# A change to a kernel

A Trainium2 kernel in raw Bass. Each change is traced through the code before it is run; then its result is given, and at the end why.

## The inputs

From the reference program:

~~~python
D_MODEL = 2048
BATCH = 1
SEQ = 256
DEPTH = 1
CHUNK = 64
Q_BLOCK = 128
FOX_HEADS = 8
FOX_HEAD_DIM = 128
FOX_WIDTH = FOX_HEADS * FOX_HEAD_DIM
HG_HEADS = 8
HG_KEY_DIM = 128
HG_VAL_DIM = 128
HG_KW = HG_HEADS * HG_KEY_DIM
HG_VW = HG_HEADS * HG_VAL_DIM
PEER_HEADS = 8
PEER_NKEYS = 128
PEER_EXPERTS = PEER_NKEYS * PEER_NKEYS
PEER_DKEY = 256
PEER_HALF = PEER_DKEY // 2
PEER_TOPK = 16
PEER_TOK_BLOCK = 128
EPS = 1e-6
SPLIT_SIZES = (FOX_WIDTH, FOX_WIDTH, FOX_WIDTH, FOX_HEADS,
               HG_KW, HG_KW, HG_VW, HG_VW,
               D_MODEL, D_MODEL)
N_IN = sum(SPLIT_SIZES)
kernel_name = "fox_hgrn2_peer_gated_hybrid"
_drawn_inputs = setup_inputs
def setup_inputs(seed: int = 0) -> dict:
    key = jax.random.key(seed)
    ks = jax.random.split(key, 16)
    f32 = jnp.float32
    nrm = lambda k, shape, s: (jax.random.normal(k, shape, f32) * s)
    return {
        "x": nrm(ks[0], (BATCH, SEQ, D_MODEL), 1.0),
        "norm1_g": 1.0 + nrm(ks[1], (DEPTH, D_MODEL), 0.02),
        "w_in": nrm(ks[2], (DEPTH, D_MODEL, N_IN), D_MODEL ** -0.5),
        "fox_f_bias": 2.0 + nrm(ks[3], (DEPTH, FOX_HEADS), 0.1),
        "hg_lb_logits": nrm(ks[4], (DEPTH + 1, HG_KW), 0.1),
        "hg_norm_g": 1.0 + nrm(ks[5], (DEPTH, HG_VW), 0.02),
        "w_a_up": nrm(ks[6], (DEPTH, FOX_WIDTH, D_MODEL), FOX_WIDTH ** -0.5),
        "w_b_up": nrm(ks[7], (DEPTH, HG_VW, D_MODEL), HG_VW ** -0.5),
        "w_o": nrm(ks[8], (DEPTH, D_MODEL, D_MODEL), D_MODEL ** -0.5),
        "norm2_g": 1.0 + nrm(ks[9], (DEPTH, D_MODEL), 0.02),
        "peer_wq": nrm(ks[10], (DEPTH, D_MODEL, PEER_HEADS * PEER_DKEY), D_MODEL ** -0.5),
        "peer_keys": nrm(ks[11], (DEPTH, PEER_HEADS, 2, PEER_NKEYS, PEER_HALF), PEER_HALF ** -0.5),
        "peer_u": nrm(ks[12], (DEPTH, PEER_EXPERTS, D_MODEL), D_MODEL ** -0.5),
        "peer_v": nrm(ks[13], (DEPTH, PEER_EXPERTS, D_MODEL), (PEER_HEADS * PEER_TOPK) ** -0.5),
        "norm_f_g": 1.0 + nrm(ks[14], (D_MODEL,), 0.02),
    }
def setup_inputs(seed=0):
    import zlib
    import numpy as np
    out = dict(_drawn_inputs(seed))
    spreads = {}
    factors = {'norm1_g': 4.518,
     'fox_f_bias': 3.882,
     'hg_lb_logits': 8.0,
     'hg_norm_g': 21.357,
     'norm2_g': 64.0,
     'norm_f_g': 7.763}
    for name, (base, spread) in spreads.items():
        noise = np.random.default_rng([zlib.crc32(name.encode()), seed]).standard_normal(out[name].shape)
        drawn = base * np.exp(spread * noise) if base else spread * noise
        out[name] = __import__('jax').numpy.asarray(drawn.astype(out[name].dtype))
    for name, factor in factors.items():
        out[name] = (out[name] * factor).astype(out[name].dtype)
    return out
~~~

## The kernel

This version passes the check below. Parts that the changes do not touch are left out, as marked.

~~~python
import numpy as np
import concourse.bass as bass
from concourse import mybir
from contextlib import ExitStack
P = 128
S = 256
NT = S // P
D = 2048
KD = D // P
H = 8
HW = H * P
GW = 512
# ... lines 13 to 15 left out
TOPK = 16
NSEL = H * TOPK
# ... lines 18 to 23 left out
G_HQF, G_HIG, G_FQK, G_FV, G_GA, G_AUP, G_GB, G_WO, G_WQ, G_END = 0, 4, 8, 12, 14, 18, 22, 30, 34, 38
# ... lines 25 to 27 left out
    return (HW if narrow else D) // P // UK
UNIT0 = [sum(units_of(i) for i in range(g)) for g in range(G_END + 1)]
# ... lines 30 to 45 stand in the diff
    uses = [("vectors", 0)] + [(f"h{n}", n % 2) for n in range(4)]
    for lv in range(MASKED):
# ... lines 48 to 50 left out
    for pair in range(4):
# ... lines 52 to 60 left out
def use_number(name):
    half, count = half_of(name), 0
    for other, h in USES:
# ... lines 64 to 69 stand in the diff
class Chain:
    def __init__(self, engine, sem):
        self.engine, self.sem, self.n, self.turn = engine, sem, 0, 0
    def link(self, instruction):
        self.n += 1
        instruction.then_inc(self.sem, 1)
        self.engine.wait_ge(self.sem, self.n + self.turn)
    def enter(self, i, links):
        self.turn, self.start, self.links = i * links, self.n, links
    def leave(self, turns):
        assert self.n - self.start == self.links, (self.n - self.start, self.links)
        self.n, self.turn = self.start + self.links * turns, 0
def build(nc, x, norm1_g, w_in, fox_f_bias, hg_lb_logits, hg_norm_g, w_a_up, w_b_up, w_o, norm2_g,
          peer_wq, peer_keys, peer_u, v_gather, v_dense, norm_f_g, out):
    fp32, u32, f32r = mybir.dt.float32, mybir.dt.uint32, mybir.dt.float32r
    ALU, ACT, AX = mybir.AluOpType, mybir.ActivationFunctionType, mybir.AxisListType
    ds = bass.ds
# ... lines 87 to 94 left out
    u_rows = peer_u.rearrange("l e d -> (l e) d")
    ctx = ExitStack()
    with ctx:
        def sb(name, shape, dt=fp32):
            return ctx.enter_context(nc.sbuf_tensor(name, shape, dt))
        def sem(name):
            return ctx.enter_context(nc.semaphore(name))
# ... lines 102 to 105 left out
        wff = sb("wff", [P, KD, H])
        wff_hi, wff_lo = sb("wff_hi", [P, KD, H], f32r), sb("wff_lo", [P, KD, H], f32r)
        ff_bias = sb("ff_bias", [H, 1])
        c_tok = sb("c_tok", [P, NT, H])
        lb = sb("lb", [P, 4, H])
# ... lines 111 to 119 stand in the diff
        def at(name, kib, shape, dt=fp32):
            return nc.alloc_sbuf_tensor_at(name, [P, *shape], dt, offset=arena_at + int(kib * 1024))
        X = at("X", 0, [NT, D])
        hT_hi = at("hT_hi", 16, [KD, S], f32r)
        hT_lo = at("hT_lo", 32, [KD, S], f32r)
        raw = at("raw", 48, [2, UK, GW])
        w_hi = at("w_hi", 64, [2, UK, GW], f32r)
        w_lo = at("w_lo", 80, [2, UK, GW], f32r)
        slots = at("slots", 32, [SLOTS, D])
        scores = at("scores", 16, [NT, 16, P])
        Z1 = at("Z1", 96, [16 * S])
        h2T_hi = at("h2T_hi", 96, [KD, S], f32r)
        N1 = at("N1", 112, [NT, D])
        ob_hi = at("ob_hi", 112, [H, S], f32r)
        ob_lo = at("ob_lo", 120, [H, S], f32r)
        Z2 = at("Z2", 128, [16 * S])
        h2T_lo = at("h2T_lo", 128, [KD, S], f32r)
        ya_hi = at("ya_hi", 128, [H, S], f32r)
# ... lines 138 to 140 left out
        T2 = at("T2", 168, [16 * S])
        A2 = at("A2", 184, [3 * HW])
        masks = at("masks", 196, [LEVELS, P])
        weight_of1 = at("weight_of1", 32, [P, P])
        weight_of = [[at(f"weight_of0_{q}", kib, [P // PIECES, P]) for q, kib in enumerate((16, 128, 144, 168))],
# ... lines 146 to 149 left out
        gain_f = at("gain_f", 16, [D])
        starts = [at(f"starts{n}", kib, [CW]) for n, kib in enumerate((123, 125.5, 195, 197.5, 165.5))]
        ff_room = at("ff_room", 200, [2 * KB])
        room = [0]
        def carve(name, *shape, dt=fp32):
# ... lines 155 to 161 stand in the diff
        spot = [0]
        def spare(name, *shape, dt=fp32):
# ... lines 164 to 166 left out
        topv, topf, topi = spare("topv", 16, TOPK), spare("topf", 16, TOPK), spare("topi", 16, TOPK, dt=u32)
        best = spare("best", NT, NSEL)
        expert = at("expert", 200, [NT, NSEL], u32)
        bpos, bposf, rest = spare("bpos", 3, NSEL, dt=u32), spare("bposf", 3, NSEL), spare("rest", 2 * P)
        ij = spare("ij", NT, 2, NSEL)
# ... lines 172 to 182 left out
        level = [T2[:, 0:8 * S], T2[:, 8 * S:16 * S]]
        hg_gain = T2[:, 0:HW]
        prob = T2[:, 2 * HW:2 * HW + 2 * 384].rearrange("p (a s) -> p a s", a=2)
        probT = T2[:, 3 * HW:3 * HW + 2 * 384].rearrange("p (a s) -> p a s", a=2)
        squares = T2[:, 0:4 * GW].rearrange("p (a n) -> p a n", n=GW)
        gain2 = T1[:, 0:D]
        cand, hot = T2[:, 0:2 * S], T2[:, 2 * S:4 * S]
        attn = A2[:, 0:2 * HW].rearrange("p (u s) -> p u s", s=P)
        attn_across = A2[:, 2 * HW:3 * HW].rearrange("p (h s) -> p h s", s=P)
        yaT = A2[:, 0:2 * HW].rearrange("p (h s) -> p h s", h=H)
        keys_sb = A2[:, 0:2 * HW].rearrange("p (u d) -> p u d", d=P)
        ff = T2[0:H, 0:4 * S].rearrange("p (n s) -> p n s", s=S)
        neg_c = ff_room[0:H, 0:S]
        iota_p = ff_room[:, S:S + P]
        acc = ctx.enter_context(nc.psum_tensor("acc", [P, 2, 2 * GW], fp32))
        scr = ctx.enter_context(nc.psum_tensor("scr", [P, 2, 2 * GW], fp32))
# ... lines 199 to 201 left out
        unit_done, group_done = sem("unit_done"), sem("group_done")
        acc_free = [sem("acc_free0"), sem("acc_free1")]
        scr_ready = [sem("scr_ready0"), sem("scr_ready1")]
        scr_free = [sem("scr_free0"), sem("scr_free1")]
        consts_ready, pool_step, dve_step = sem("consts_ready"), sem("pool_step"), sem("dve_step")
        squared, mean_ready, root_ready, normed = sem("squared"), sem("mean_ready"), sem("root_ready"), sem("normed")
        r_ready, h2_ready = sem("r_ready"), sem("h2_ready")
# ... lines 209 to 222 left out
        ga_ready, gb_ready, gb_used = sem("ga_ready"), sem("gb_ready"), sem("gb_used")
        merged_hi, merged_split = sem("merged_hi"), sem("merged_split")
        keys_in, gain2_in, gain_f_in, keys_copied, q_copied = sem("keys_in"), sem("gain2_in"), sem("gain_f_in"), sem("keys_copied"), sem("q_copied")
        h_used = sem("h_used")
        shifted, gate_exp, expert_ready = sem("shifted"), sem("gate_exp"), sem("expert_ready")
# ... lines 228 to 237 stand in the diff
        e_hi_ready, e_ready, v_hi_ready, v_ready, v_used = (
            sem("e_hi_ready"), sem("e_ready"), sem("v_hi_ready"), sem("v_ready"), sem("v_used"))
# ... lines 240 to 242 left out
        def _(sp):
# ... lines 244 to 247 left out
            def load(src, cols, m, u, wait=True):
                if wait:
                    sp.wait_ge(lo_ready, u - 1)
                    sp.sem_inc(granted_w, 1)
                sp.dma_start(raw[:, m % 2, :, :], src[:, m * UK:(m + 1) * UK, cols]).then_inc(raw_landed[m % 2], 16)
# ... lines 253 to 257 left out
            for m in range(4):
                load(w_in_d, slice(COL_HQ, COL_HQ + GW), m, m, wait=m >= 2)
            sp.dma_start(wff[:, :, :], w_in_d[:, :, COL_FF:COL_FF + H]).then_inc(small_in, 16)
# ... lines 261 to 292 left out
        def _(pool):
            g = nc.gpsimd
            steps = Chain(pool, pool_step)
# ... lines 296 to 323 left out
            for lv in range(LEVELS):
# ... lines 325 to 331 left out
                if lv < LEVELS - 2:
                    last = g.tensor_tensor(e_up, b_up, ref, ALU.subtract)
# ... lines 334 to 338 left out
                           ).then_inc(hg_gain_in, 16)
            pool.wait_ge(ya_split, 2)
# ... lines 341 to 376 stand in the diff
                    pool.wait_ge(v_used, 2 * P // PIECES)
                    pool.dma_start(gain_f[:, :], norm_f_g.rearrange("(l f) -> l f", l=1).partition_broadcast(P)
                                   .rearrange("q l f -> q (l f)")).then_inc(gain_f_in, 16)
                if s == CRING - 1:
                    pool.wait_ge(scattered, 2 + NT * P // SC)
                if s >= CRING:
                    pool.wait_ge(x_added, s - CRING + 1)
                pool.sem_inc(granted, 1)
# ... lines 385 to 388 left out
        def _(act):
            a = nc.scalar
            def hi(g, m, i=0, per=0):
# ... lines 392 to 395 left out
                a.activation(w_hi[:, m % 2, :, :], raw[:, m % 2, :, :], ACT.Copy).then_inc(hi_ready, 1)
# ... lines 397 to 400 left out
            a.activation(N1[:, 1, :], X[:, 1, :], ACT.Square, accum_out=stat[:, 0, 1:2]).then_inc(squared, 1)
# ... lines 402 to 404 left out
            def split_hi(name, to, ready):
                half = half_of(name)
                act.wait_ge(scr_ready[half], use_number(name))
                a.activation(to, scr[:, half, :].rearrange("p (k s) -> p k s", k=to.shape[1]),
                             ACT.Copy).then_inc(ready, 1)
# ... lines 410 to 463 left out
            def exps(pair):
                for n in range(4 * pair, 4 * pair + 4):
# ... lines 466 to 469 left out
                    a.activation(p, p, ACT.Exp, bias=fstat[:, 0, n:n + 1],
                                 accum_out=fstat[:, 1, n:n + 1]).then_inc(exp_ready, 1)
# ... lines 472 to 524 left out
            def square_x(n):
                act.wait_ge(normed, 4 + n + 1)
                for t in range(NT):
                    done = 1 + NT * n + t
                    act.wait_ge(squared, done)
                    a.activation(squares[:, done % 4, :], X[:, t, n * GW:(n + 1) * GW], ACT.Square,
                                 accum_out=stat[:, 5, 4 * t + n:4 * t + n + 1]).then_inc(squared, 1)
# ... lines 532 to 546 left out
            for t in range(NT):
                a.activation(N1[:, t, :], N1[:, t, :], ACT.Copy, scale=stat[:, 3, t:t + 1]).then_inc(h2_ready, 1)
            hi(G_WQ + 1, 2)
            hi(G_WQ + 1, 3)
# ... lines 551 to 602 stand in the diff
                    act.wait_ge(v_used, 4 * pair - 4)
                q, at0 = 2 * pair // (P // PIECES), 2 * pair % (P // PIECES)
                for t in range(NT):
                    last = a.activation(e_hi[:, pair % 2, t, :],
                                        weight_of[t][q][:, at0:at0 + 2, :].rearrange("p a s -> p (a s)"), ACT.Copy)
                last.then_inc(e_hi_ready, 1)
            high_e(0)
            for n in range(BLOCKS):
# ... lines 611 to 613 left out
                a.activation(v_hi[:, n % 2, :], v_raw[n % RAWS][:, :], ACT.Copy).then_inc(v_hi_ready, 1)
# ... lines 615 to 617 left out
            for n in range(NT):
                act.wait_ge(y_summed, n + 1)
                a.activation(junk, X[:, n, :], ACT.Square, accum_out=stat[:, 0, n:n + 1]).then_inc(squared, 1)
# ... lines 621 to 624 left out
        def _(dve):
# ... lines 626 to 632 stand in the diff
            def lo(g, m):
# ... lines 634 to 639 left out
            def inverse_root(n, width, count):
                m, root, r, s = (stat[:, k, 0:n] for k in (1, 2, 3, 4))
                v.tensor_scalar(m, stat[:, 0, 0:n], 1.0 / width, EPS, ALU.mult, ALU.add).then_inc(mean_ready, 1)
# ... lines 643 to 648 left out
            def lo_h(n, second=False):
                half = scratch(f"h2{n}" if second else f"h{n}")
                done, to_hi, to_lo = (4 + n + 1, h2T_hi, h2T_lo) if second else (n + 1, hT_hi, hT_lo)
                dve.wait_ge(h_hi_ready, done)
# ... lines 653 to 655 left out
                dve.wait_ge(h_ready, done)
                dve.sem_inc(scr_free[half], 1)
            half = scratch("vectors")
            link(v.tensor_copy(vecT[:, :], scr[:, half, 0:16]))
            dve.sem_inc(scr_free[half], 1)
# ... lines 661 to 686 left out
            def copy_group(g, to):
                dve.wait_ge(group_done, g + 1)
                src = acc[:, g % 2, :]
                if len(to.shape) == 3:
                    src = src.rearrange("p (t n) -> p t n", t=NT)
# ... lines 692 to 903 left out
            def times_ya(n):
                dve.wait_ge(group_done, G_AUP + n + 1)
                dve.wait_ge(ga_ready, n + 1)
                part = T1[:, n * 2 * GW:(n + 1) * 2 * GW]
# ... lines 908 to 941 left out
            def add_yb(n):
# ... lines 943 to 946 left out
                part = T1[:, n * 2 * GW:(n + 1) * 2 * GW]
# ... lines 948 to 976 left out
            def add_residual(n):
                dve.wait_ge(group_done, G_WO + n + 1)
                cols = slice(n * GW, (n + 1) * GW)
                part = X[:, :, cols]
                link(v.tensor_tensor(part, part, acc[:, n % 2, :].rearrange("p (t n) -> p t n", t=NT), ALU.add))
                dve.sem_inc(acc_free[n % 2], 1)
                dve.wait_ge(gain2_in, 16)
                v.tensor_tensor(N1[:, :, cols], part, gain2[:, cols].unsqueeze(1).to_broadcast([P, NT, GW]),
                                ALU.mult).then_inc(normed, 1)
# ... lines 986 to 1003 left out
            dve.sem_inc(r_ready, 1)
            def top16(values, src, indices):
                w = src.shape[1]
                link(v.max(values[:, 0:8], src))
                v.max_index(indices[:, 0:8], values[:, 0:8], src)
                link(v.match_replace(rest[:, 0:w], values[:, 0:8], src, -3.0e38))
                link(v.max(values[:, 8:16], rest[:, 0:w]))
# ... lines 1011 to 1042 stand in the diff
                dve.sem_inc(q_copied, 1)
            def copy_scores(n):
                half = scratch(f"score{n}")
                for t in range(NT):
                    link(v.tensor_scalar(scores[:, t, 4 * n:4 * n + 4, :],
# ... lines 1048 to 1057 stand in the diff
                copy_q(n - 1)
                lo(G_WQ + n, 2)
                copy_scores(n - 1)
                if n < 3:
                    top_keys(0, 2 * n - 2)
                lo(G_WQ + n, 3)
# ... lines 1064 to 1092 stand in the diff
                dve.wait_ge(gate_exp, t + 1)
# ... lines 1094 to 1106 stand in the diff
                dve.wait_ge(ij_landed, t + 1)
                v.tensor_copy(ijT[:, t, :, :], scr[:, 0, 0:2 * P].rearrange("p (c s) -> p c s", c=2)
                              ).then_inc(ij_ready, 1)
                dve.wait_ge(ij_ready, t + 1)
            def copy_gate(t):
                dve.wait_ge(gate_landed, t + 1)
# ... lines 1113 to 1141 stand in the diff
                for t in range(NT):
                    last = v.tensor_tensor(e_lo[:, pair % 2, t, :],
                                           weight_of[t][q][:, at0:at0 + 2, :].rearrange("p a s -> p (a s)"),
                                           e_hi[:, pair % 2, t, :].bitcast(fp32), ALU.subtract)
                last.then_inc(e_ready, 1)
            def add_start(s):
# ... lines 1148 to 1151 left out
                v.scalar_tensor_tensor(out=X[:, t, 0:CW], in0=starts[s % CRING][:, :], scalar=weight[:, t, k:k + 1],
                                       in1=X[:, t, 0:CW], op0=ALU.mult, op1=ALU.add).then_inc(x_added, 1)
# ... lines 1154 to 1164 left out
            dve.wait_ge(x_added, NT * NSEL)
            y = [acc[:, :, :].rearrange("p a n -> p (a n)"), scr[:, :, :].rearrange("p a n -> p (a n)")]
            dve.wait_ge(v_used, 2 * BLOCKS)
            for t in range(NT):
                v.tensor_tensor(X[:, t, CW:D], y[t][:, 0:DW], X[:, t, CW:D], ALU.add).then_inc(y_summed, 1)
# ... lines 1170 to 1172 left out
            for n in range(2 * NT):
                t, cols = n // 2, slice(n % 2 * D // 2, (n % 2 + 1) * D // 2)
                v.scalar_tensor_tensor(out=X[:, t, cols], in0=X[:, t, cols], scalar=stat[:, 3, t:t + 1],
                                       in1=gain_f[:, cols], op0=ALU.mult, op1=ALU.mult).then_inc(y_ready, 1)
        @block.tensor
        def _(pe):
            t_ = nc.tensor
            def enter(name):
                if use_number(name) > 1:
                    pe.wait_ge(scr_free[half_of(name)], use_number(name) - 1)
                return half_of(name)
            def done(name, last):
                last.then_inc(scr_ready[half_of(name)], 1)
            def transposed_unit(g, m, src, i=0, per=0):
# ... lines 1187 to 1191 left out
                for k in range(UK):
                    kk = m * UK + k
                    for f in range(FB):
                        to, cols = acc[:, g % 2, f * S:(f + 1) * S], slice(f * P, (f + 1) * P)
# ... lines 1196 to 1202 left out
            def natural_unit(g, m, src, i=0, per=0):
# ... lines 1204 to 1208 left out
                for k in range(UK):
                    kk = m * UK + k
                    for t in range(NT):
                        to, cols = acc[:, g % 2, t * GW:(t + 1) * GW], slice(t * P, (t + 1) * P)
# ... lines 1213 to 1306 left out
            def logits(pair):
                half = enter(f"qk{pair}")
                for b in range(2):
                    h = 2 * pair + b
                    for t in range(NT):
                        at0, width = b * GW + (0, P)[t], (t + 1) * P
                        to = scr[:, half, at0:at0 + width]
# ... lines 1314 to 1415 left out
            def turn_ij(t):
                if t:
                    pe.wait_ge(ij_ready, t)
                pe.wait_ge(expert_ready, 4 * t + 4)
                for c in range(2):
                    last = t_.transpose(scr[:, 0, c * P:(c + 1) * P], ij[:, t, c, :], ident[:, :])
                last.then_inc(ij_landed, 1)
# ... lines 1423 to 1451 stand in the diff
                e_cols = slice(n % 2 * P, (n % 2 + 1) * P)
                for c in range(2):
                    pe.wait_ge(v_ready, 2 * n + c + 1)
                    for t in range(NT):
                        flat = (acc, scr)[t][:, :, :].rearrange("p a n -> p (a n)")
                        eh, el = e_hi[:, n // 2 % 2, t, e_cols], e_lo[:, n // 2 % 2, t, e_cols]
                        for at0, end in VPIECES[c]:
                            to, cols = flat[:, at0:end], slice(at0, end)
# ... lines 1460 to 1484 left out
~~~

## The check

Each version is built for the chip and then run in the instruction-level simulator with its race detector on. The run must end, and the outputs must be finite and agree with the reference within bounds. A version can fail by a data race, a semaphore race, a deadlock, NaN or inf, wrong values, a read of memory that it has not written, or a refusal by the build. The simulator fills memory that was never written with NaN and refuses most reads of bytes that still belong to an earlier tile. The race detector takes semaphore waits and drains, with what follows from them, as order. Queue order serves between TensorE's matmuls and transposes, except in the row-tile case below; on another engine it does not order a compute instruction's write after an earlier compute instruction's read, whatever the distance. It also counts as data races, when nothing orders them, two engines on one PSUM bank and 32-partition quadrant, reads included; two matmuls from different row tiles of one tiling mode into one bank and quadrant; and two Pool instructions in which different Q7 cores both read or both write the same 16 partitions, the cores being counted from each operand's start partition. A wait on an engine's compute instruction covers its earlier compute instructions. Most reads of SBUF or PSUM bytes last written under another tensor's name are refused, padding included.

## Change 1, to the kernel above

~~~diff
--- before.py
+++ after.py
@@ -30,16 +30,21 @@
 LEVELS = 8
 MASKED = LEVELS - 1
 SLOTS = 8
-ROUNDS = H * TOPK // SLOTS
+GATHERS = NT * NSEL
+FOUR = 4
+GROUPS = GATHERS // FOUR
 SC = 4
 CW = 640
 DW = D - CW
 VHALF = (slice(0, 768), slice(768, DW))
 VPIECES = (((0, 512), (512, 768)), ((768, 1024), (1024, DW)))
 BLOCKS = P
+BATCHES = P // SC
 CRING = 5
 RAWS = 3
 PIECES = 4
+SPREAD_FROM, SPREAD_TWICE = 44, 52
+IJ_GROUP = 56
 NEG = -1.0e30
 TANH_A, TANH_B = 0.7978845608028654, 0.044715
 def scratch_uses():
@@ -64,6 +69,12 @@
         count += h == half
         if other == name:
             return count
+def on_pool(q):
+    return q % FOUR == FOUR - 1 and q != GATHERS - 1
+def spread(g):
+    twice = 2 * max(0, g - SPREAD_TWICE)
+    first = max(0, min(g, SPREAD_TWICE) - SPREAD_FROM) + twice
+    return range(first, first + (g >= SPREAD_FROM) + (g >= SPREAD_TWICE))
 def halves(a, size):
     blocks = a.rearrange("p (n u h) -> p n u h", u=2, h=size // 2)
     return blocks[:, :, 0, :], blocks[:, :, 1, :]
@@ -111,9 +122,7 @@
         stat = sb("stat", [P, 6, 16])
         fstat = sb("fstat", [P, 3, 16])
         iota16 = sb("iota16", [P, TOPK])
-        stage = sb("stage", [P, 2, SLOTS], u32)
         gsum = sb("gsum", [P, 2, H])
-        ij_stage = sb("ij_stage", [P, 2, SC])
         KB = 256
         arena_at = (nc.sbuf_base + 31) // 32 * 32
         sb("arena", [P, 202 * KB])
@@ -155,7 +164,7 @@
             lo, room[0] = room[0], room[0] + int(np.prod(shape)) * 4
             assert room[0] <= 16 * 1024
             return nc.alloc_sbuf_tensor_at(name, [P, *shape], dt, offset=arena_at + 96 * 1024 + lo)
-        weight, gate, hid = carve("weight", NT, NSEL), carve("gate", NSEL), carve("hid", 3, NSEL)
+        weight, gate, hid = carve("weight", NT, NSEL), carve("gate", NSEL), carve("hid", 4, NSEL)
         ijT, gateT = carve("ijT", NT, 2, P), carve("gateT", NT, P)
         hot_a, hot_b = carve("hot_a", 2, SC, P), carve("hot_b", 2, SC, P)
         hot_a1 = at("hot_a1", 160, [4, SC, P])
@@ -228,10 +237,11 @@
         granted, granted_w = sem("granted"), sem("granted_w")
         row_landed = [sem(f"row_landed{j}") for j in range(SLOTS)]
         row_used = [sem(f"row_used{j}") for j in range(SLOTS)]
+        h2_rows, product_ready = sem("h2_rows"), sem("product_ready")
         tanh_in, tanh_ready, weight_ready = sem("tanh_in"), sem("tanh_ready"), sem("weight_ready")
         ij_landed, ij_ready, gate_landed, gateT_ready = sem("ij_landed"), sem("ij_ready"), sem("gate_landed"), sem("gateT_ready")
         a_dist, a_ready, b_hot_ready, hot_used, scattered = (
-            sem("a_dist"), [sem("a_ready0"), sem("a_ready1_even"), sem("a_ready1_odd")], sem("b_hot_ready"), sem("hot_used"), sem("scattered"))
+            sem("a_dist"), [sem("a_ready0"), sem("a_ready1_pool"), sem("a_ready1_dve"), sem("a_ready1_act")], sem("b_hot_ready"), sem("hot_used"), sem("scattered"))
         start_landed = [sem(f"start_landed{j}") for j in range(CRING)]
         x_added = sem("x_added")
         v_landed = [sem(f"v_landed{j}") for j in range(RAWS)]
@@ -341,36 +351,35 @@
             pool.dma_start(keys_sb, keys_d).then_inc(keys_in, 16)
             pool.wait_ge(merged_split, 4)
             pool.dma_start(gain2, norm2_g.partition_broadcast(P).rearrange("q l f -> q (l f)")).then_inc(gain2_in, 16)
-            for t in range(NT):
-                for pair in range(4):
-                    pool.wait_ge(expert_ready, 4 * t + pair + 1)
-                    first_round = t * ROUNDS + pair * ROUNDS // 4
-                    with pool.Fori(0, ROUNDS // 8) as i:
-                        steps.enter(i, 2)
-                        for side in range(2):
-                            steps.link(g.tensor_copy(stage[:, side, :], expert[:, t, ds(
-                                pair * NSEL // 4 + (2 * i + side) * SLOTS, SLOTS)]))
-                            for j in range(SLOTS):
-                                if t == 0 and pair == 0 and side == 0 and j == 2:
-                                    pool.wait_ge(group_done, G_END)
-                                pool.wait_ge(row_used[j], 1 + first_round + 2 * i + side)
-                                pool.sem_inc(granted, 1)
-                                pool.indirect_dma_start(
-                                    slots[:, j, :], None, u_rows,
-                                    bass.IndirectOffsetOnAxis(ap=stage[:, side, j:j + 1], axis=0)
-                                ).then_inc(row_landed[j], 16)
-                        steps.leave(ROUNDS // 8)
-            with pool.Fori(0, P // SC // 4) as i:
-                steps.enter(i, 2)
-                for side in range(2):
-                    pool.wait_ge(hot_used, P // SC - 1 + 2 * (2 * i + side))
-                    steps.link(g.tensor_copy(ij_stage[:, side, :], ijT[:, 1, 0, ds((2 * i + side) * 2 * SC, SC)]))
-                    pool.sem_inc(granted, 1)
-                    for c in range(SC):
-                        last = g.tensor_scalar(hot_a1[:, 2 * side, c, :], iota_p, ij_stage[:, side, c:c + 1], None,
-                                               ALU.is_equal)
-                    last.then_inc(a_ready[1], 1)
-                steps.leave(P // SC // 4)
+            def gather(q):
+                t, k, j = q // NSEL, q % NSEL, q % SLOTS
+                if k % (2 * TOPK) == 0:
+                    pool.wait_ge(expert_ready, q // (2 * TOPK) + 1)
+                if q == 2:
+                    pool.wait_ge(group_done, G_END)
+                if q >= SLOTS:
+                    pool.wait_ge(row_used[j], q // SLOTS)
+                pool.sem_inc(granted, 1)
+                pool.indirect_dma_start(slots[:, j, :], None, u_rows,
+                                        bass.IndirectOffsetOnAxis(ap=expert[:, t, k:k + 1], axis=0)
+                                        ).then_inc(row_landed[j], 16)
+            def product(q):
+                j = q % SLOTS
+                pool.wait_ge(row_landed[j], 16 * (q // SLOTS + 1))
+                g.tensor_tensor(slots[:, j, :], slots[:, j, :], N1[:, q // NSEL, :], ALU.mult).then_inc(product_ready, 1)
+            pool.wait_ge(h2_ready, NT)
+            for n in range(GROUPS):
+                for q in range(FOUR * n, FOUR * n + FOUR):
+                    gather(q)
+                if n:
+                    product(FOUR * n - 1)
+            for n in range(0, BATCHES, 2):
+                pool.wait_ge(hot_used, BATCHES + n - 1)
+                pool.sem_inc(granted, 1)
+                for c in range(SC):
+                    last = g.tensor_scalar(hot_a1[:, n % 4, c, :], iota_p, ijT[:, 1, 0, n * SC + c:n * SC + c + 1], None,
+                                           ALU.is_equal)
+                last.then_inc(a_ready[1], 1)
             pool.wait_ge(h_used, 2)
             for s in range(NT * NSEL):
                 if s == NSEL:
@@ -551,52 +560,67 @@
             with act.Fori(0, 2) as i:
                 for m in range(4):
                     hi(G_WQ + 2, m, i, 4)
-            def scatter_out(t, n, done, pieces):
-                act.wait_ge(hot_used, 2 + done + 1)
-                src = acc[:, n % 2, 0:SC * P].rearrange("p (s a) -> p s a", a=P)
+            def rows_to_psum(t):
+                act.wait_ge(h2_ready, NT)
                 if t:
-                    a.activation(weight_of1[:, :, ds(pieces, SC)].rearrange("p a s -> p s a"), src, ACT.Copy
+                    for q in range(NSEL - SLOTS, NSEL):
+                        if not on_pool(q):
+                            act.wait_ge(row_used[q % SLOTS], q // SLOTS + 1)
+                for half in range(2):
+                    if t == 0:
+                        act.wait_ge(acc_free[half], 1 + G_END // 2)
+                    a.activation(acc[:, half, :], N1[:, t, half * 2 * GW:(half + 1) * 2 * GW], ACT.Copy
+                                 ).then_inc(h2_rows, 1)
+            def sum_product(q):
+                act.wait_ge(product_ready, q // FOUR + 1)
+                row = slots[:, q % SLOTS, :]
+                a.activation(row, row, ACT.Copy, accum_out=hid[:, q // NSEL, q % NSEL:q % NSEL + 1]
+                             ).then_inc(row_used[q % SLOTS], 1)
+            def weight_curves(t):
+                act.wait_ge(shifted, t + 1)
+                a.activation(gate[:, :], gate[:, :], ACT.Exp).then_inc(gate_exp, 1)
+                act.wait_ge(tanh_in, t + 1)
+                a.activation(hid[:, 2, :], hid[:, 2, :], ACT.Tanh).then_inc(tanh_ready, 1)
+            def scatter_out(t, n):
+                act.wait_ge(hot_used, 2 + t * BATCHES + n + 1)
+                src = scr[:, n % 2, SC * P:2 * SC * P].rearrange("p (s a) -> p s a", a=P)
+                tokens = slice(n * SC, (n + 1) * SC)
+                if t:
+                    a.activation(weight_of1[:, :, tokens].rearrange("p a s -> p s a"), src, ACT.Copy
                                  ).then_inc(scattered, 1)
                     return
                 for q in range(PIECES):
                     w = P // PIECES
-                    to = weight_of[t][q][:, :, ds(pieces, SC)].rearrange("p a s -> p s a")
+                    to = weight_of[t][q][:, :, tokens].rearrange("p a s -> p s a")
                     last = a.activation(to, src[:, :, q * w:(q + 1) * w], ACT.Copy)
                 last.then_inc(scattered, 1)
-            def hot_first(t, side, n, made):
-                act.wait_ge(hot_used, P // SC - 1 + n if t else 1 + n)
-                to = (hot_a, hot_a1)[t]
+            def hot_first(t, n):
+                act.wait_ge(hot_used, BATCHES + n - 1 if t else 1 + n)
+                to = hot_a1[:, n % 4, :, :] if t else hot_a[:, n % 2, :, :]
                 for c in range(SC):
-                    last = a.activation(to[:, side, c, :], iota_p, ACT.Abs, scale=-1.0,
-                                        bias=ijT[:, t, 0, ds(n * SC + c, 1)])
+                    last = a.activation(to[:, c, :], iota_p, ACT.Abs, scale=-1.0,
+                                        bias=ijT[:, t, 0, n * SC + c:n * SC + c + 1])
                 last.then_inc(a_dist, 1)
-                act.wait_ge(a_dist, 1 + made)
-                a.activation(to[:, side, :, :], to[:, side, :, :], ACT.Relu, scale=-1.0,
-                             bias=1.0).then_inc(a_ready[2 * t], 1)
-            for t in range(NT):
-                act.wait_ge(shifted, t + 1)
-                a.activation(gate[:, :], gate[:, :], ACT.Exp).then_inc(gate_exp, 1)
-                act.wait_ge(tanh_in, t + 1)
-                a.activation(hid[:, 1, :], hid[:, 1, :], ACT.Tanh).then_inc(tanh_ready, 1)
-                if t == 0:
+                act.wait_ge(a_dist, BATCHES + n // 4 + 1 if t else n + 1)
+                a.activation(to, to, ACT.Relu, scale=-1.0, bias=1.0).then_inc(a_ready[3 if t else 0], 1)
+            rows_to_psum(0)
+            for i in range(GROUPS):
+                if i == GROUPS // 2 - 1:
+                    rows_to_psum(1)
+                if i < GROUPS - 1:
+                    sum_product(FOUR * i + FOUR - 1)
+                if i == GROUPS // 2 + 1:
+                    weight_curves(0)
                     act.wait_ge(ij_ready, 1)
-                    with act.Fori(0, P // SC // 4) as i:
-                        for k in range(4):
-                            n = 4 * i + k
-                            hot_first(0, k % 2, n, n)
-                            scatter_out(0, k, n, n * SC)
-            hot_first(1, 1, 1, P // SC)
-            def four_batches(i, last=False):
-                for k in range(4):
-                    n = 4 * i + k
-                    if k == 0:
-                        hot_first(1, 3, n + 3, P // SC + 1 + 2 * i)
-                    if k == 2 and not last:
-                        hot_first(1, 1, n + 3, P // SC + 2 + 2 * i)
-                    scatter_out(1, k % 2, P // SC + n, n * SC)
-            with act.Fori(0, P // SC // 4 - 1) as i:
-                four_batches(i)
-            four_batches(P // SC // 4 - 1, True)
+                for n in spread(i):
+                    hot_first(0, n)
+                    scatter_out(0, n)
+            weight_curves(1)
+            act.wait_ge(ij_ready, 2)
+            for n in range(BATCHES):
+                if n % 4 == 0:
+                    hot_first(1, n + 3)
+                scatter_out(1, n)
             act.wait_ge(scattered, 2 + NT * P // SC)
             def high_e(pair):
                 if pair >= 2:
@@ -626,7 +650,7 @@
             v = nc.vector
             steps = Chain(dve, dve_step)
             link = steps.link
-            for free in (*acc_free, *row_used, gb_used):
+            for free in (*acc_free, gb_used):
                 dve.sem_inc(free, 1)
             for free in (hot_used, scattered):
                 dve.sem_inc(free, 2)
@@ -1011,32 +1035,42 @@
                 link(v.max_index(indices[:, 8:16], values[:, 8:16], rest[:, 0:w]))
             def top_keys(t, u):
                 top16(topv[:, u, :], scores[:, t, u, :], topi[:, u, :])
-            def top_pairs(t, pair):
+            def select_part(t, pair, part):
                 us, hs = slice(4 * pair, 4 * pair + 4), slice(2 * pair, 2 * pair + 2)
-                link(v.tensor_copy(topf[:, us, :], topi[:, us, :]))
+                ks = slice(2 * pair * TOPK, 2 * (pair + 1) * TOPK)
                 tv = topv[:, us, :].rearrange("p (h c) k -> p h c k", c=2)
                 tf = topf[:, us, :].rearrange("p (h c) k -> p h c k", c=2)
-                cands = cand.rearrange("p (h i j) -> p h i j", i=TOPK, j=TOPK)
-                link(v.tensor_tensor(cands, tv[:, :, 0, :].unsqueeze(3).to_broadcast([P, 2, TOPK, TOPK]),
-                                     tv[:, :, 1, :].unsqueeze(2).to_broadcast([P, 2, TOPK, TOPK]), ALU.add))
-                ks = slice(2 * pair * TOPK, 2 * (pair + 1) * TOPK)
-                for h in range(2):
+                if part < 4:
+                    top_keys(t, 4 * pair + part)
+                if part == 4:
+                    link(v.tensor_copy(topf[:, us, :], topi[:, us, :]))
+                    cands = cand.rearrange("p (h i j) -> p h i j", i=TOPK, j=TOPK)
+                    link(v.tensor_tensor(cands, tv[:, :, 0, :].unsqueeze(3).to_broadcast([P, 2, TOPK, TOPK]),
+                                         tv[:, :, 1, :].unsqueeze(2).to_broadcast([P, 2, TOPK, TOPK]), ALU.add))
+                if part in (4, 5):
+                    h = part - 4
                     kh = slice((2 * pair + h) * TOPK, (2 * pair + h + 1) * TOPK)
                     top16(best[:, t, kh], cand[:, h * S:(h + 1) * S], bpos[:, 0, kh])
-                v.tensor_scalar(bpos[:, 1, ks], bpos[:, 0, ks], 4, None, ALU.logical_shift_right)
-                link(v.tensor_scalar(bpos[:, 2, ks], bpos[:, 0, ks], TOPK - 1, None, ALU.bitwise_and))
-                link(v.tensor_copy(bposf[:, 0:2, ks], bpos[:, 1:3, ks]))
-                hots = hot.rearrange("p (m i) -> p m i", i=TOPK)
-                hot4 = hot.rearrange("p (h m i) -> p h m i", m=TOPK, i=TOPK)
-                for c in range(2):
+                if part == 6:
+                    v.tensor_scalar(bpos[:, 1, ks], bpos[:, 0, ks], 4, None, ALU.logical_shift_right)
+                    link(v.tensor_scalar(bpos[:, 2, ks], bpos[:, 0, ks], TOPK - 1, None, ALU.bitwise_and))
+                    link(v.tensor_copy(bposf[:, 0:2, ks], bpos[:, 1:3, ks]))
+                if part in (6, 7):
+                    c = part - 6
+                    hots = hot.rearrange("p (m i) -> p m i", i=TOPK)
+                    hot4 = hot.rearrange("p (h m i) -> p h m i", m=TOPK, i=TOPK)
                     link(v.tensor_tensor(hots, bposf[:, c, ks].unsqueeze(2).to_broadcast([P, 2 * TOPK, TOPK]),
                                          iota16[:, :].unsqueeze(1).to_broadcast([P, 2 * TOPK, TOPK]), ALU.is_equal))
                     link(v.tensor_tensor(hot4, hot4, tf[:, :, c, :].unsqueeze(2).to_broadcast([P, 2, TOPK, TOPK]),
                                          ALU.mult))
                     link(v.tensor_reduce(ij[:, t, c, ks], hots, AX.X, ALU.add))
-                link(v.scalar_tensor_tensor(out=bposf[:, 2, ks], in0=ij[:, t, 0, ks], scalar=float(P),
-                                            in1=ij[:, t, 1, ks], op0=ALU.mult, op1=ALU.add))
-                v.tensor_copy(expert[:, t, ks], bposf[:, 2, ks]).then_inc(expert_ready, 1)
+                if part == 7:
+                    link(v.scalar_tensor_tensor(out=bposf[:, 2, ks], in0=ij[:, t, 0, ks], scalar=float(P),
+                                                in1=ij[:, t, 1, ks], op0=ALU.mult, op1=ALU.add))
+                    v.tensor_copy(expert[:, t, ks], bposf[:, 2, ks]).then_inc(expert_ready, 1)
+            def later_part(n):
+                pairs = n // 8 + 1
+                select_part(pairs // 4, pairs % 4, n % 8)
             def copy_q(n):
                 copy_group(G_WQ + n, T2[:, D + n % 2 * 2 * GW:D + (n % 2 + 1) * 2 * GW])
                 copied(G_WQ + n)
@@ -1048,10 +1082,6 @@
                                          scr[:, half, t * GW:(t + 1) * GW].rearrange("p (u n) -> p u n", n=P),
                                          stat[:, 3, t:t + 1], None, ALU.mult))
                 dve.sem_inc(scr_free[half], 1)
-            def select(t, pair):
-                for u in range(4 * pair, 4 * pair + 4):
-                    top_keys(t, u)
-                top_pairs(t, pair)
             for n in range(1, 4):
                 lo(G_WQ + n, 0)
                 lo(G_WQ + n, 1)
@@ -1064,29 +1094,38 @@
                 if n < 3:
                     top_keys(0, 2 * n - 1)
                 else:
-                    top_pairs(0, 0)
+                    for part in range(4, 8):
+                        select_part(0, 0, part)
             copy_q(3)
+            later_part(0)
+            later_part(1)
             copy_scores(3)
-            def hot_second(t, side, n):
-                dve.wait_ge(hot_used, t * P // SC + 1 + n)
+            later_part(2)
+            def hot_second(t, n):
+                dve.wait_ge(hot_used, t * BATCHES + 1 + n)
                 for c in range(SC):
-                    token = ds(n * SC + c, 1)
-                    last = v.tensor_scalar(hot_b[:, side, c, :], iota_p, ijT[:, t, 1, token], gateT[:, t, token],
+                    token = slice(n * SC + c, n * SC + c + 1)
+                    last = v.tensor_scalar(hot_b[:, n % 2, c, :], iota_p, ijT[:, t, 1, token], gateT[:, t, token],
                                            ALU.is_equal, ALU.mult)
                 last.then_inc(b_hot_ready, 1)
-            def dots(t, first, n, between=None):
-                with dve.Fori(0, n) as i:
-                    for j in range(SLOTS):
-                        if between is not None and j % 2 == 0:
-                            between(i, j // 2)
-                        dve.wait_ge(row_landed[j], (t * ROUNDS + first + 1 + i) * 16)
-                        v.scalar_tensor_tensor(out=slots[:, j, :], in0=slots[:, j, :], scalar=1.0, in1=N1[:, t, :],
-                                               op0=ALU.mult, op1=ALU.mult,
-                                               accum_out=hid[:, 0, ds((i + first) * SLOTS + j, 1)]
-                                               ).then_inc(row_used[j], 1)
+            def hot_first(n):
+                dve.wait_ge(hot_used, BATCHES + n - 1)
+                v.tensor_tensor(hot_a1[:, n % 4, :, :], iota_p.unsqueeze(1).to_broadcast([P, SC, P]),
+                                ijT[:, 1, 0, n * SC:(n + 1) * SC].unsqueeze(2).to_broadcast([P, SC, P]),
+                                ALU.is_equal).then_inc(a_ready[2], 1)
+            def dot(q):
+                t, k, j = q // NSEL, q % NSEL, q % SLOTS
+                row = N1[:, t, :]
+                if k >= 2:
+                    dve.wait_ge(h2_rows, 2 * t + 2)
+                    row = acc[:, :, :].rearrange("p a n -> p (a n)")
+                dve.wait_ge(row_landed[j], 16 * (q // SLOTS + 1))
+                v.scalar_tensor_tensor(out=slots[:, j, :], in0=slots[:, j, :], scalar=1.0, in1=row,
+                                       op0=ALU.mult, op1=ALU.mult, accum_out=hid[:, t, k:k + 1]
+                                       ).then_inc(row_used[j], 1)
             def weights(t):
                 for j in range(SLOTS):
-                    dve.wait_ge(row_used[j], 1 + (t + 1) * ROUNDS)
+                    dve.wait_ge(row_used[j], (t + 1) * NSEL // SLOTS)
                 g3 = gate[:, :].rearrange("p (h k) -> p h k", h=H)
                 b3 = best[:, t, :].rearrange("p (h k) -> p h k", h=H)
                 v.tensor_tensor(g3, b3, b3[:, :, 0:1].to_broadcast([P, H, TOPK]), ALU.subtract).then_inc(shifted, 1)
@@ -1094,13 +1133,13 @@
                 link(v.tensor_reduce(gsum[:, 0, :], g3, AX.X, ALU.add))
                 link(v.reciprocal(gsum[:, 1, :], gsum[:, 0, :]))
                 link(v.tensor_tensor(g3, g3, gsum[:, 1, :].unsqueeze(2).to_broadcast([P, H, TOPK]), ALU.mult))
-                z, w = hid[:, 0, :], hid[:, 1, :]
+                z, w = hid[:, t, :], hid[:, 2, :]
                 link(v.tensor_tensor(w, z, z, ALU.mult))
                 link(v.tensor_scalar(w, w, TANH_A * TANH_B, TANH_A, ALU.mult, ALU.add))
                 v.tensor_tensor(w, w, z, ALU.mult).then_inc(tanh_in, 1)
                 dve.wait_ge(tanh_ready, t + 1)
-                link(v.scalar_tensor_tensor(out=hid[:, 2, :], in0=w, scalar=1.0, in1=z, op0=ALU.add, op1=ALU.mult))
-                v.scalar_tensor_tensor(out=weight[:, t, :], in0=hid[:, 2, :], scalar=0.5, in1=gate[:, :],
+                link(v.scalar_tensor_tensor(out=hid[:, 3, :], in0=w, scalar=1.0, in1=z, op0=ALU.add, op1=ALU.mult))
+                v.scalar_tensor_tensor(out=weight[:, t, :], in0=hid[:, 3, :], scalar=0.5, in1=gate[:, :],
                                        op0=ALU.mult, op1=ALU.mult).then_inc(weight_ready, 1)
                 dve.wait_ge(weight_ready, t + 1)
             def copy_ij(t):
@@ -1113,29 +1152,30 @@
                 v.tensor_copy(gateT[:, t, :], scr[:, 1, 0:P]).then_inc(gateT_ready, 1)
                 dve.wait_ge(gateT_ready, t + 1)
             dve.wait_ge(h2_ready, NT)
-            for pair in range(4):
-                dots(0, pair * ROUNDS // 4, ROUNDS // 8)
-                select(*((0, pair + 1) if pair < 3 else (1, 0)))
-                dots(0, (2 * pair + 1) * ROUNDS // 8, ROUNDS // 8)
-            weights(0)
-            dve.sem_inc(h_used, 1)
-            dots(1, 0, 2)
-            copy_ij(0)
-            copy_gate(0)
-            select(1, 1)
-            dots(1, 2, 3)
-            select(1, 2)
-            dots(1, 5, 2)
-            select(1, 3)
-            dots(1, 7, 1)
-            copy_ij(1)
-            dots(1, 8, 8, lambda i, k: hot_second(0, k % 2, 4 * i + k))
+            for i in range(GROUPS):
+                for q in range(FOUR * i, FOUR * i + FOUR):
+                    if not on_pool(q):
+                        dot(q)
+                    if q % FOUR == 1 and i + 3 < IJ_GROUP:
+                        later_part(i + 3)
+                if i == GROUPS // 2 - 1:
+                    copy_ij(0)
+                if i == GROUPS // 2 + 1:
+                    weights(0)
+                    dve.sem_inc(h_used, 1)
+                if i == GROUPS // 2 + 2:
+                    copy_gate(0)
+                if i == IJ_GROUP:
+                    copy_ij(1)
+                for n in spread(i):
+                    hot_second(0, n)
             weights(1)
             dve.sem_inc(h_used, 1)
             copy_gate(1)
-            with dve.Fori(0, P // SC // 2) as i:
-                for k in range(2):
-                    hot_second(1, k, 2 * i + k)
+            for n in range(BATCHES):
+                if n % 4 == 1:
+                    hot_first(n)
+                hot_second(1, n)
             def low_e(pair):
                 dve.wait_ge(e_hi_ready, pair + 1)
                 q, at0 = 2 * pair // (P // PIECES), 2 * pair % (P // PIECES)
@@ -1423,29 +1463,29 @@
             def turn_gate(t):
                 pe.wait_ge(weight_ready, t + 1)
                 t_.transpose(scr[:, 1, 0:P], weight[:, t, :], ident[:, :]).then_inc(gate_landed, 1)
-            def scatter(t, side, n, half_n=0, place=0):
-                pe.wait_ge(scattered, t * P // SC + 1 + n)
-                pe.wait_ge(*((a_ready[1 + side], 1 + half_n) if t else (a_ready[0], 1 + n)))
-                pe.wait_ge(b_hot_ready, t * P // SC + 1 + n)
+            def scatter(t, n):
+                pe.wait_ge(scattered, t * BATCHES + 1 + n)
+                if t == 0:
+                    pe.wait_ge(a_ready[0], n + 1)
+                else:
+                    pe.wait_ge(a_ready[(1, 2, 1, 3)[n % 4]], n // 2 + 1 if n % 2 == 0 else n // 4 + 1)
+                pe.wait_ge(b_hot_ready, t * BATCHES + 1 + n)
                 for c in range(SC):
-                    last = t_.matmul(acc[:, side, c * P:(c + 1) * P], hot_b[:, side, c, :],
-                                     hot_a1[:, place, c, :] if t else hot_a[:, side, c, :],
+                    last = t_.matmul(scr[:, n % 2, (SC + c) * P:(SC + c + 1) * P], hot_b[:, n % 2, c, :],
+                                     hot_a1[:, n % 4, c, :] if t else hot_a[:, n % 2, c, :],
                                      start=True, stop=True)
                 last.then_inc(hot_used, 1)
             pe.wait_ge(scr_free[0], use_number("score2"))
             pe.wait_ge(scr_free[1], use_number("score3"))
-            pe.wait_ge(acc_free[0], 1 + G_END // 2)
-            pe.wait_ge(acc_free[1], 1 + G_END // 2)
             turn_ij(0)
             turn_gate(0)
-            turn_ij(1)
-            with pe.Fori(0, P // SC // 2) as i:
-                for side in range(2):
-                    scatter(0, side, 2 * i + side)
+            for n in range(BATCHES):
+                if n == spread(IJ_GROUP)[0]:
+                    turn_ij(1)
+                scatter(0, n)
             turn_gate(1)
-            with pe.Fori(0, P // SC // 4) as i:
-                for k in range(4):
-                    scatter(1, k % 2, 4 * i + k, 2 * i + k // 2, k)
+            for n in range(BATCHES):
+                scatter(1, n)
             pe.wait_ge(scattered, 2 + NT * P // SC)
             for n in range(BLOCKS):
                 pe.wait_ge(e_ready, n // 2 + 1)
~~~

### Trace

**Step 1. Hunks in order.**
- Constants: GATHERS = 256, GROUPS = 64, BATCHES = 32, SPREAD_FROM 44, SPREAD_TWICE 52, IJ_GROUP 56.
- `on_pool` and `spread` are added.
- `stage` and `ij_stage` are dropped; `hid` grows from 3 to 4 rows.
- Semaphores `h2_rows` and `product_ready` are added; `a_ready` has four entries.
- Pool: unrolled gathers, products of every fourth row, even batches of `hot_a1`.
- ACT: `rows_to_psum` into `acc`, `sum_product`, `weight_curves`, scatter-out from `scr`, and `hot_first`.
- DVE: `row_used` loses its initial increment. Selection after pair 0 is cut into 56 parts, of which 53 are interleaved with dots; `hot_first` is added, and the t=0 `hot_second` calls are spread out.
- PE: scatter goes to `scr[:, n % 2, 512:1024]`, with `turn_ij(1)` in the middle of the t=0 scatters.

**Step 2. Does `spread` cover every batch once?**
spread(43) is empty, spread(44) = {0}, spread(51) = {7}, spread(52) = {8, 9}, spread(56) = {16, 17}, spread(63) = {30, 31}. That is 32 batches with no gap. `turn_ij(1)` stands before scatter 16, and DVE's `copy_ij(1)` stands before `hot_second(0, 16)`. These agree.

**Step 3. Does the row_used protocol balance?**
Pool waits `row_used[j] >= q // SLOTS` from q = 8. Each slot is used 32 times. For j = 3 the increments come from ACT's `sum_product`. For j = 7 there are 31 from ACT and the last, q = 255, from DVE, because `q != GATHERS - 1` excludes it from Pool. DVE's increment follows gather 255, which waited for 31, so no wait can be met by two alternatives. `weights(0)` wants 16 and `weights(1)` wants 32, and both are reached.

**Step 4. Does the Pool/ACT/DVE ring stall?**
Gathers of group n need rows 4n-8 to 4n-5. Product 4n-5 is issued in Pool group n-1, and ACT sums it at i = n-2. At i = 31, `rows_to_psum(1)` waits for DVE rows up to 126, whose gathers need only row 118 and below. At i = 33 ACT first sums 135, whose product follows gathers 136 to 139; those need dots 128 to 130 and sum 131, all earlier. `weights(0)` on DVE then meets `weight_curves(0)`. No cycle appears.

**Step 5. Are experts ready in time?**
Part n = i + 3 runs in DVE group i. Pair p ends at n = 8p-1, in group 8p-4. Pair 1 ends at i = 4, while gather 32 is in group 8. Pair 7 ends at n = 55, i = 52, while gather 224 is in group 56. The wait `q // (2 * TOPK) + 1` gives 1 to 8, which matches `expert_ready`.

**Step 6. PSUM use.**
`acc` is four banks holding one 2048-column row set. DVE reads it as its only PSUM input, with `slots` in SBUF as the other; the Trainium skill's PSUM page allows at most one PSUM tensor input on VectorE. The t=0 copy waits `acc_free[half] >= 20`, that is 1 + 19 groups. The t=1 copy waits DVE rows 120 to 126, and dots 128 and 129 read N1 instead. PE scatter takes the upper bank of each `scr` half, while `turn_ij` and `turn_gate` take the lower banks. Scatter n waits for scatter-out n-2. No shared bank is left unguarded.

**Step 7. Space and operands.**
Visible carves: 1024 + 512 + 2048 + 2048 + 1024 + 4096 + 4096 = 14848 bytes, under 16384. Whether a left-out line carves more is not printed. Pool's products have SBUF operands only, all starting at partition 0, and `pool.wait_ge(h2_ready, NT)` orders N1.

**Step 8. Which bytes does the earlier scatter-out write?**
`scatter_out(0, n)` writes `weight_of[0][q][:, :, tokens]` for all four pieces. These stand at 16, 128, 144 and 168 KiB, each [32, 128] fp32, so 16 KiB per partition. Piece 0 covers 16 to 32 KiB. `scores = at("scores", 16, [NT, 16, P])` is 2·16·128·4 = 16 KiB at the same place. Piece 3 covers 168 to 184 KiB, which is `T2`, and `cand, hot = T2[:, 0:2 * S], T2[:, 2 * S:4 * S]` live at 168 to 172 KiB. Are `scores`, `cand` and `hot` dead by batch 0?

**Step 9. Following the dates.**
Batch 0 is at i = 44. DVE in group 44 runs `later_part(47)`, the last part of pair 6, then `hot_second(0, 0)`. Parts 48 to 55 (t = 1, pair 3) run in groups 45 to 52. Parts 48 to 51 call `top_keys(1, 12..15)`, reading `scores[:, 1, 12..15, :]` at 30 to 32 KiB in groups 45 to 48. Parts 52 to 55 write and read `cand` and `hot` in groups 49 to 52. The areas are live.

**Step 10. Does anything hold ACT back?**
`scatter_out(0, 0)` waits `hot_used >= 3`, so PE's scatter 0 must be done. That needs `a_ready[0] >= 1` and `b_hot_ready >= 1`. The latter comes from DVE's `hot_second(0, 0)` in group 44, before part 48. ACT then writes columns 0 to 3 of all 32 rows of piece 0; row 28 lies exactly on `scores[:, 1, 12, 0:4]`, rows 29 to 31 on the next three.

On the other side, does DVE's part 48 wait for ACT? It follows dots 180 and 181, whose gathers need rows 172 and 173, and Pool's earlier gathers need sums no later than 171. That is before ACT's group 44 tail. DVE has no wait on `scattered` there. So ACT's write and DVE's `top_keys(1, 12)` read are unordered in both directions.

The removed version had all `select` calls before `dots(1, 8, 8, ...)` issued `hot_second`, so this ordering was lost by the change.

**Step 11. What follows from the overlap.**
By part 51 the chain through sum 183 and gather 191 orders DVE after batch 0, so `scores[:, 1, 15, 0:4]` would then hold another tensor's data. Part 52 also writes `cand` over piece 3's first batches. Those are later consequences of the same mistake; the first pair is already unordered.

**Step 12. Remaining places.**
The t=1 `hot_a1` waits give 31 + n, which is scatter n-4 of t=1, so place reuse closes. `a_ready` indices (1, 2, 1, 3) match Pool for even n, DVE for n % 4 == 1 and ACT for n % 4 == 3. `weight_of1` over `slots` is written only after `weights(1)`.

**Step 13. Weighing.**
The expected failure is the ACT write of `weight_of0_0` against DVE's reads of `scores` for the last pair, a conflict unordered on every schedule, with `weight_of0_3` over `cand` and `hot` behind it. A refusal for reading bytes written under another name is the rival report; the race is the better forecast.

Verdict before the run: it fails with a data race (chance of passing: 5 in 100).

### Result

The version failed with a data race.

~~~text
RaceCondition: Single-core race (core 0)
WRITE(weight_of0_0_72) without proper synchronization with prior op READ(scores_56) which is DVE instruction #815, but this WRITE is only synchronized with DVE instructions through #810.
Prior Instruction I-7411 : DVE MatchReplace out=[dt.float32@rest_105_set:[[256, 128], [1, 128]]] in=[dt.float32@topv_98_set+192:[[256, 128], [1, 8]], dt.float32@scores_56_set+3584:[[4096, 128], [1, 128]]] imm_value=-3e+38  update:S[dve_step]++1
Current Instruction I-4482 : ACT Activation wait:S[hot_used]>=3 out=[dt.float32@weight_of0_0_72_set:[[4096, 128], [1, 4], [128, 32]]] in=[dt.float32@scr_set+512:[[2048, 128], [128, 4], [1, 32]], 0, 1, 0] func=ActivationFunctionType.Copy 
~~~

## Trying a fix

Steps 9 and 10 found this fault: ACT's write of `weight_of0_0` at `hot_used>=3` is `scatter_out(0, 0)`; DVE #815, a `match_replace` on `scores` at element 3584, t=1, u=12, is part 48, beyond #810. Every part must precede `hot_second(0, 0)`; an ACT wait on `expert_ready` would deadlock DVE at batch 4.

~~~diff
--- before.py
+++ after.py
@@ -1157,6 +1157,8 @@
                     if not on_pool(q):
                         dot(q)
-                    if q % FOUR == 1 and i + 3 < IJ_GROUP:
-                        later_part(i + 3)
+                    if q % FOUR == 1 and i < SPREAD_FROM:
+                        for n in range(3 + i * (IJ_GROUP - 3) // SPREAD_FROM,
+                                       3 + (i + 1) * (IJ_GROUP - 3) // SPREAD_FROM):
+                            later_part(n)
                 if i == GROUPS // 2 - 1:
                     copy_ij(0)
~~~

Parts 3 to 55, 53 in all, now fall in groups 0 to 43, nine of which take two. `b_hot_ready` from group 44 then puts every use of `scores`, `cand` and `hot` before ACT's first scatter-out. No part comes later than before and none adds a cross-engine wait, so experts stay in time and no cycle arises. The left-out placement of the `spare` tensors is the main risk, since `ij` is now read midway through the scatters. Chance of passing: 77 in 100.

The patched version passed the check.

The pass confirms that the reported pair is ordered and that no hidden fault fails the check; it was not run on a chip. The patch cures the fault and gives up one part per group: nine groups take two. The left-out placement of the `spare` tensors was a risk that the try could not read off the page; only the pass answers it. Starting `spread` in group 53 would also put batch 0 after the last part, but 11 groups of at most two batches hold only 22 of the 32, so it would need three batches in some groups; it was not run. "would deadlock DVE at batch 4" misplaces the stop: with ACT held at the start of `scatter_out(0, 0)`, `hot_first(0, 1)` never comes and scatter 1 never runs, so `hot_second(0, 3)` in group 47 waits without end for `hot_used >= 4`, before dot 192 and batch 4.

## Why change 1 failed

The deciding rule, from the check's terms, is that a wait on an engine covers only its instructions up to the counted increment. ACT's wait reaches back through PE to `b_hot_ready`, and no further into DVE's queue.

Before the change, `select(1, 3)` preceded `dots(1, 8, 8, ...)`, which first issued `hot_second`.

A chip is harmed too: the Trainium skill's architecture page makes engines independent, and by part 51 the waits put batch 0's write before the read of `scores[:, 1, 15, 0:4]` (not run).

The trace in hindsight. Steps 8 to 10 decided it and hold: placement, dates of the last selection parts, then the missing wait.

Step 11 recounts: sum 183 comes at ACT i = 45, after batch 0; gather 191 waits for it, and dot 192 precedes part 51. That overwrite was not run. Its second conflict, `cand` and `hot` over `weight_of0_3`, was never reported; in the patched version parts 52 to 55 also precede batch 0.

Step 7's carve total, 14848 bytes, left unprinted carves open. The patched version was built with the same carves, so the assert in `carve` held; its run bears out what steps 4 and 6 say of stalls and PSUM, in the simulator only.

To carry over. When a change starts one stage's output earlier, among another stage's remaining work, list every tensor placed on the output's bytes and check that a wait covers the last read and the last write of each, not merely the producer's own input.
